# A change to a kernel

A Trainium2 kernel in Tile. Each change is traced through the code before it is run; then its result is given, and at the end why.

## The inputs

From the reference program:

~~~python
D_MODEL = 1024
BATCH = 1
SEQ = 512
DEPTH = 1
CTX_LEN = 256
GRID_W = 64
N_MIXERS = 3
LAYER_TYPES = tuple(i % N_MIXERS for i in range(DEPTH))
N_ATTN = LAYER_TYPES.count(0)
N_S5 = LAYER_TYPES.count(1)
N_HG = LAYER_TYPES.count(2)
DA_HEADS = 8
DA_HEAD_DIM = 64
DA_V_DIM = 2 * DA_HEAD_DIM
Q_BLOCK = 128
ROPE_THETA = 10000.0
S5_GROUP = 16
S5_GROUPS = D_MODEL // S5_GROUP
S5_STATE = 64
HG_HEADS = 8
HG_KEY = D_MODEL // HG_HEADS
HG_VAL = D_MODEL // HG_HEADS
HG_CHUNK = 32
PEER_HEADS = 8
PEER_NKEYS = 128
PEER_EXPERTS = PEER_NKEYS * PEER_NKEYS
PEER_QDIM = 256
PEER_TOPK = 16
PEER_BLOCK = 128
LN_EPS = 1e-5
RMS_EPS = 1e-6
DN_ALPHA = (2 * DEPTH) ** 0.25
DN_BETA = (8 * DEPTH) ** -0.25
kernel_name = "hybrid_diffattn_s5_hgrn2_peer_dit"
F32 = jnp.float32
~~~

The reference program's inputs, by name, type and shape:

~~~text
x: float32 [1, 512, 1024]
c: float32 [1, 1024]
ctx: float32 [1, 256, 1024]
c_ctx: float32 [1024]
ada_w: float32 [1, 1024, 6144]
ada_b: float32 [1, 6144]
ln_g: float32 [1, 2, 1024]
ln_b: float32 [1, 2, 1024]
da_w_in: float32 [1, 1024, 3072]
da_w_out: float32 [1, 1024, 1024]
da_lam_q: float32 [1, 2, 64]
da_lam_k: float32 [1, 2, 64]
da_subln: float32 [1, 128]
s5_lam_re: float32 [0, 2, 64, 64]
s5_lam_im: float32 [0, 2, 64, 64]
s5_log_dt: float32 [0, 2, 64]
s5_b_re: float32 [0, 2, 64, 64, 16]
s5_b_im: float32 [0, 2, 64, 64, 16]
s5_c_re: float32 [0, 2, 64, 16, 64]
s5_c_im: float32 [0, 2, 64, 16, 64]
s5_d: float32 [0, 1024]
s5_w_glu: float32 [0, 1024, 2048]
hg_w_in: float32 [0, 1024, 5120]
hg_w_out: float32 [0, 1024, 1024]
hg_norm: float32 [0, 1024]
hg_lb: float32 [1, 1024]
peer_wq: float32 [1, 1024, 2048]
peer_keys: float32 [1, 2, 128, 128]
peer_u: float32 [1, 16384, 1024]
peer_v: float32 [1, 16384, 1024]
~~~

## The kernel

This version passes the check below. Parts that the changes do not touch are left out, as marked.

~~~python
import math
from contextlib import ExitStack
import numpy as np
import concourse.bass as bass
import concourse.tile as tile
from concourse import mybir
F32 = mybir.dt.float32
FR = mybir.dt.float32r
BF = mybir.dt.bfloat16
HF = mybir.dt.float16
I32 = mybir.dt.int32
U32 = mybir.dt.uint32
AF = mybir.ActivationFunctionType
OP = mybir.AluOpType
AX = mybir.AxisListType
PSUM = bass.MemoryType.PSUM
D = 1024
T = 512
C = 256
S = T + C
KB = D // 128
H = 8
NT = T // 128
E = 16384
TK = 16
DT = 3
TD = DT * 128
SPILL = 48
WITH_CHOICE = {DT: (10, 0), 0: (11, 3), 1: (14, 3), 2: (9, 3)}
WITH_GATES = (2, 2)
HOLD = 3
CH = 16
OB = (2, 1, 2, 2)
GA = 1
GS = 2.0 ** 15
AHEAD = 6
TM = 5
# ... lines 38 to 44 stand in the diff
ADA_FROM = 0.55
ALPHA = 2.0 ** 0.25
LAM_INIT = 0.8 - 0.6 * math.exp(0.0)
def timed(units, start, length=1.0):
    total = max(sum(u[0] for u in units), 1e-9)
    out, done = [], 0.0
    for u in units:
        out.append((start + length * (done + 0.5 * u[0]) / total, u))
        done += u[0]
    return out
def interleave(*streams):
    at = [0] * len(streams)
    late = None
    while True:
        left = [i for i, s in enumerate(streams) if at[i] < len(s)]
        if not left:
            break
        i = min(left, key=lambda i: streams[i][at[i]][0])
        u = streams[i][at[i]][1]
        emit, after = u[1:3]
        if late and len(u) > 3:
            late()
            late = None
        if emit:
            emit()
        if late:
            late()
        late = after
        at[i] += 1
    if late:
        late()
class Pinned:
    def __init__(self, net, engine):
        self.net, self.engine = net, engine
    def __getattr__(self, name):
        def call(*args, **kwargs):
            ins = getattr(self.engine, name)(*args, **kwargs)
            self.net.pin(ins, ins)
            return ins
        return call
class Net:
    def __init__(self, tc, a, out, dump=None, stop=None):
        self.tc, self.nc, self.a, self.out = tc, tc.nc, a, out
        self.dump = dump or {}
        self.stop = stop
    def build(self):
        with ExitStack() as es:
            self.es = es
            tc = self.tc
            self.cp = es.enter_context(tc.tile_pool(name="cp", bufs=1))
            self.pinned = {}
            self.V = Pinned(self, self.nc.vector)
            self.A = Pinned(self, self.nc.scalar)
            self.T = Pinned(self, self.nc.tensor)
            self.P = Pinned(self, self.nc.gpsimd)
            self.consts()
            for phase in (self.attention, self.mix, self.peer):
                phase()
                if self.stop == phase.__name__ or self.stop == "route" and phase == self.peer:
                    break
            if self.stop == "attention":
                self.wh.release()
                self.wpool.release()
                self.onpool.release()
            if self.stop == "mix":
                self.u2p.release()
    def debug(self, name, ap):
        if name in self.dump:
            self.nc.sync.dma_start(self.dump[name], ap)
    def hi_lo(self, hi, lo, src, lo_engine=None, hi_engine=None):
        nc = self.nc
        (hi_engine or nc.scalar).activation(hi, src, AF.Copy)
        return (lo_engine or nc.vector).tensor_tensor(lo, src, hi.bitcast(F32), op=OP.subtract)
    def mm3(self, out, pairs, first=True, last=True):
        nc = self.nc
        n = len(pairs)
        for i, (lh, ll, rh, rl) in enumerate(pairs):
            ins = nc.tensor.matmul(out, lh, rh, start=first and i == 0, stop=False)
            begun = begun if i else ins
            nc.tensor.matmul(out, lh, rl, start=False, stop=False)
# ... lines 125 to 131 left out
    def consts(self):
# ... lines 133 to 143 left out
        self.modc = cp.tile([128, 32], F32, name="modc")
# ... lines 145 to 148 left out
    def attention(self):
        nc, a, tc = self.nc, self.a, self.tc
        self.dram = self.es.enter_context(tc.tile_pool(name="dram", bufs=1, space=bass.MemoryType.DRAM))
        op = self.onpool = tc.alloc_tile_pool(name="on", bufs=1, side="right")
# ... lines 153 to 165 left out
        def load(key):
            for k in range(len(RAW), min(key + 1, 24 + H)):
# ... lines 168 to 171 left out
        def split(key):
            for k in range(len(WU), min(key + 1, 24)):
# ... lines 174 to 178 left out
        self.pw = tc.alloc_tile_pool(name="pw", bufs=1, space=PSUM, reuse_waits="tile")
        qkv_bank = self.long_bank = lambda: self.pw.tile([128, 512], F32, name="qkv", bufs=3)
        FIRST = [(0, T, C), (0, 0, T), (1, 0, T)]
        with tc.tile_pool(name="st", bufs=1) as st, tc.tile_pool(name="stp", bufs=1, space=PSUM) as sp:
# ... lines 183 to 206 left out
            def weights(key):
                load(key)
                self.pin(self.loaded, self.loaded)
            def parted(key):
                hi = wp.tile([128, KB, 128], FR, name="whi", bufs=3)
                lo = wp.tile([128, KB, 128], FR, name="wlo", bufs=3)
                self.hi_lo(hi, lo, RAW[key], V, A)
                WU[key] = (hi, lo)
# ... lines 215 to 246 left out
            def sums(g, *which):
                for i in which:
                    key, lo, m = FIRST[i]
                    if g == 0:
                        BANKS[i] = qkv_bank()
                    hi_, lo_ = WU[key]
                    self.pin(*self.mm3(BANKS[i][:, :m], [(hi_[:, g], lo_[:, g], uh[:, g, lo:lo + m], ul[:, g, lo:lo + m])],
                                       first=g == 0, last=g == KB - 1))
            columns(0)
            tokens(0)
            weights(0)
            columns(1)
            tokens(1)
            weights(1)
            for g in range(2, 4):
                tokens(g)
                columns(g)
            for g in range(KB):
                split_columns(g, 0)
                if g > 0:
                    modulate(g - 1)
                if g > 1:
                    sums(g - 2, 0, 1)
                gains(g, 0)
                if g < 2:
                    keep(8)
                if g == 1:
                    parted(0)
                if g > 1:
                    sums(g - 2, 2)
                split_columns(g, 1)
                if g + 4 < KB:
                    tokens(g + 4)
                    columns(g + 4)
                gains(g, 1)
                if g < 2:
                    keep(16)
                if g > 0:
                    inputs(g - 1)
                if g == 1:
                    parted(1)
            weights(2)
            weights(3)
            SY.dma_start(cosT, a["cosT"])
            SY.dma_start(sinT, a["sinT"])
            modulate(KB - 1)
            sums(KB - 2, 0, 1, 2)
            inputs(KB - 1)
            parted(2)
            sums(KB - 1, 0, 1, 2)
            parted(3)
        ap = es.enter_context(tc.tile_pool(name="ap", bufs=1, reuse_waits="tile"))
        pq = es.enter_context(tc.tile_pool(name="pq", bufs=1, space=PSUM, reuse_waits="tile"))
        sbc = ap.tile([128, D], F32, name="sbc")
        nc.sync.dma_start(sbc, a["c_row"].to_broadcast([128, D]))
        lamt = ap.tile([128, 4, 64], F32, name="sq")
        nc.sync.dma_start(lamt, a["lam"].rearrange("(o a) d -> o a d", o=1).to_broadcast([128, 4, 64]))
        def weigh_second():
            nc.scalar.activation(sbc, sbc, AF.Silu)
            ls = ap.tile([128, 4], F32, name="ls")
            for c in range(2):
                nc.vector.scalar_tensor_tensor(lamt[:, c], lamt[:, c], 1.0, lamt[:, 2 + c], op0=OP.mult, op1=OP.mult,
                                               accum_out=ls[:, c:c + 1])
            nc.scalar.activation(ls[:, 2:4], ls[:, 0:2], AF.Exp)
            nc.vector.tensor_sub(ls[:, 0:1], ls[:, 3:4], ls[:, 2:3])
            nc.vector.tensor_scalar(self.nlam, ls[:, 0:1], -LAM_INIT, None, op0=OP.add)
        self.nlam = self.cp.tile([128, 1], F32, name="nlam")
        KS, QS, VT = {}, {}, {}
        def proj_units(R, name, key, lo, n, parts, pre, after):
            def part(i):
                def go():
                    if i == 0:
                        if pre:
                            pre()
                        split(key)
                        R[name] = qkv_bank()
                    if i == parts - 1:
                        load(key + 3)
                    hi_, lo_ = WU[key]
                    m = KB // parts
                    self.mm3(R[name][:, :n], [(hi_[:, kb], lo_[:, kb], uh[:, kb, lo:lo + n], ul[:, kb, lo:lo + n])
# ... lines 328 to 334 stand in the diff
            return [(cost, part(i), after if i == parts - 1 else None) for i in range(parts)]
        def rope(ps, kf):
            sw = ap.tile([128, T], F32, name="sw")
            for r in range(4):
                nc.scalar.activation(sw[32 * r:32 * r + 32], ps[32 * (r ^ 1):32 * (r ^ 1) + 32], AF.Copy)
            nc.vector.tensor_tensor(kf, ps, cosT, op=OP.mult)
            nc.vector.tensor_tensor(sw, sw, sinT, op=OP.mult)
            return sw
        def qkv_units(h):
# ... lines 344 to 351 stand in the diff
                R["sw"] = rope(R["k"], kf)
            def k_lat_post2():
                kh = R["kh"] = R.get("kh") or ap.tile([128, 2, S], FR, name="kh")
                kf = R["kf"]
                nc.vector.tensor_tensor(kf, kf, R["sw"], op=OP.add)
                self.hi_lo(kh[:, 0, :T], kh[:, 1, :T], kf)
            def k_ctx_part():
                kh = R["kh"] = R.get("kh") or ap.tile([128, 2, S], FR, name="kh")
                self.hi_lo(kh[:, 0, T:], kh[:, 1, T:], R["c"][:, :C])
            def k_ctx_post():
                k_ctx_part()
                k_send()
            def k_send():
                kh = R["kh"]
                for c in range(2):
                    ks = KS[h, c] = ap.tile([128, S], FR, name="ks", bufs=4)
                    for g in range(2):
                        nc.sync.dma_start(ks[64 * g:64 * g + 64].bitcast(F32), kh[64 * c:64 * c + 64, g].bitcast(F32))
            def q_post():
                qf = R["qf"] = ap.tile([128, T], F32, name="kf")
                R["sw"] = rope(R["q"], qf)
            def q_post2():
                qh = ap.tile([128, 2, S], FR, name="kh")
                qf = R["qf"]
                nc.vector.tensor_tensor(qf, qf, R["sw"], op=OP.add)
                nc.scalar.activation(qh[:, 0, :T], qf, AF.Copy, scale=0.125)
                nc.vector.scalar_tensor_tensor(qh[:, 1, :T], qf, 0.125, qh[:, 0, :T].bitcast(F32),
                                               op0=OP.mult, op1=OP.subtract)
                for c in range(2):
                    qs = QS[h, c] = ap.tile([128, 2, T], FR, name="qs", bufs=4)
                    for g in range(2):
                        self.stacked = nc.sync.dma_start(qs[64 * g:64 * g + 64].bitcast(F32),
                                                         qh[64 * c:64 * c + 64, :, :T].bitcast(F32))
            def v_tok(t):
                def go():
                    split(kv[1])
                    if t == 0:
                        for d in range(2):
                            VT[2 * p + d] = ap.tile([128, 2, 6, 128], FR, name="vt", bufs=3)
                    if t % 3 != 1:
                        R["v"] = qkv_bank().rearrange("p (a b) -> p a b", a=2)
                    ps = R["v", t] = R["v"]
                    if t == 5:
                        load(kv[1] + 3)
                    wv = lambda w, kb: w.rearrange("p a b -> p (a b)")[:, (kb % 4) * 256:(kb % 4 + 1) * 256]
                    ts = slice(t * 128, (t + 1) * 128)
                    self.mm3(ps[:, t % 3 % 2], [(uh[:, kb, ts], ul[:, kb, ts], wv(WU[kv[kb // 4]][0], kb), wv(WU[kv[kb // 4]][1], kb))
                                                for kb in range(KB)])
                    if t == 3:
                        split(kv[1] + 1)
                return go
            def v_post(t, n):
                def go():
                    ps = R["v", t]
                    for d in range(2):
                        vt = VT[2 * p + d]
                        self.hi_lo(vt[:, 0, t:t + n], vt[:, 1, t:t + n], ps[:, :n, d * 128:(d + 1) * 128])
                return go
            def vu(t):
                return [(2600, v_tok(t), None), (2600, v_tok(t + 1), v_post(t, 2)), (2600, v_tok(t + 2), v_post(t + 2, 1))]
            def with_post(units, i, post):
                cost, emit, after = units[i]
                units[i] = (cost, emit, lambda: (after and after(), post()))
                return units
            def k_units():
                return (proj_units(R, "k", kk, 0, T, 4, None, k_lat_post)
                        + with_post(proj_units(R, "c", kk, T, C, 2, None, k_ctx_post), 0, k_lat_post2))
            def q_units():
                return proj_units(R, "q", kq, 0, T, 4, None, q_post)
            if h == 0:
                R["c"], R["k"], R["q"] = [BANKS[i] for i in range(3)]
                V0 = with_post(vu(0), 0, q_post2)
                return ([(10, None, x) for x in (k_ctx_part, k_lat_post, k_lat_post2, k_send, q_post)]
# ... lines 425 to 433 stand in the diff
                def go():
                    ps = ST["s", t] = pq.tile([128, 2, S], F32, name="sc")
                    cut = ((0, 512, S), (0, 256, S))
                    for c in range(2):
                        for n0, n1 in zip(cut[c], cut[c][1:]):
                            for v in range(2):
                                nc.tensor.matmul(ps[:, c, n0:n1], QS[h, c][:, v, t * 128:(t + 1) * 128], KS[h, c][:, n0:n1],
                                                 start=v == 0, stop=v == 1)
                return go
            def score_post(t):
                def go():
                    m = ST["m", t] = ap.tile([128, 12], F32, name="m", bufs=4)
                    self.mark = nc.vector.tensor_reduce(m[:, 0:2], ST["s", t], axis=AX.X, op=OP.max, negate=True)
                    for c in range(2):
                        e = ST["e", t, c] = ap.tile([128, S], F32, name=f"e{c}", bufs=2 - c)
                        acc = self.s0[:, t, h:h + 1] if c == 0 else m[:, 3:4]
                        nc.scalar.activation(e, ST["s", t][:, c], AF.Exp, bias=m[:, c:c + 1], scale=1.0, accum_out=acc)
                return go
            def combine(t):
                def go():
                    m, e0, e1 = ST["m", t], ST["e", t, 0], ST["e", t, 1]
                    nc.vector.reciprocal(m[:, 5:6], m[:, 3:4])
                    nc.vector.scalar_tensor_tensor(m[:, 6:7], m[:, 5:6], self.nlam, self.s0[:, t, h:h + 1],
                                                   op0=OP.mult, op1=OP.mult)
                    nc.vector.scalar_tensor_tensor(e0, e1, m[:, 6:7], e0, op0=OP.mult, op1=OP.add)
                return go
            def trans(t, half):
                def go():
                    ps = ST["t", t, half] = pq.tile([128, 3, 128], F32, name="ta", bufs=2)
                    for j in range(3):
                        kb = 3 * half + j
                        nc.tensor.transpose(ps[:, j], ST["e", t, 0][:, kb * 128:(kb + 1) * 128], self.ident)
                return go
            def trans_post(t, half):
                def go():
                    if t % 2 == 0 and half == 0:
                        ST["a", t // 2] = ap.tile([128, 2, 6, 256], FR, name="at", bufs=2)
                    at = ST["a", t // 2]
                    s0 = (t % 2) * 128
                    self.hi_lo(at[:, 0, 3 * half:3 * half + 3, s0:s0 + 128], at[:, 1, 3 * half:3 * half + 3, s0:s0 + 128],
                               ST["t", t, half])
                return go
            def av(q, i):
                def go():
                    if i == 0:
                        ST["o", q] = pq.tile([128, 256], F32, name="ta", bufs=2)
                    at, vt = ST["a", q], VT[h]
                    self.mm3(ST["o", q],
                             [(vt[:, 0, k], vt[:, 1, k], at[:, 0, k], at[:, 1, k]) for k in range(3 * i, 3 * i + 3)],
                             first=i == 0, last=i == 1)
                return go
            def av_post(q):
                def go():
                    qs = slice(256 * q, 256 * q + 256)
                    nc.scalar.activation(self.osc[h][:, qs], ST["o", q], AF.Copy, scale=self.sub02)
                    if q == 0:
                        ST["sq"] = ap.tile([128, T], F32, name="sq")
                    nc.scalar.activation(ST["sq"][:, qs], ST["o", q], AF.Square)
                return go
            def rms():
                ST["ss"] = pq.tile([128, 512], F32, name="ta", bufs=2)
                for t in range(NT):
                    nc.tensor.matmul(ST["ss"][:, t:t + 1], ST["sq"][:, t * 128:(t + 1) * 128], self.ones, start=True, stop=True)
            def rms_post():
                v = ap.tile([128, 3, NT], F32, name="v", bufs=2)
                s0 = self.s0[:, :, h]
                nc.vector.scalar_tensor_tensor(v[:, 0], s0, 1e-6, s0, op0=OP.mult, op1=OP.mult)
                nc.vector.scalar_tensor_tensor(v[:, 0], ST["ss"][:, :NT], 1.0 / 128, v[:, 0], op0=OP.mult, op1=OP.add)
                vi = v.bitcast(I32)
                nc.vector.tensor_scalar(vi[:, 2], vi[:, 0], 1, None, op0=OP.logical_shift_right)
                nc.vector.tensor_scalar(vi[:, 1], vi[:, 2], -1.0, float(0x5f375a00), op0=OP.mult, op1=OP.add)
                for _ in range(3):
                    self.rsqrt_newton(v[:, 1], v[:, 0], v[:, 2])
                ST["r"] = v[:, 1]
            def scale():
                ST["b"] = pq.tile([128, 512], F32, name="ta", bufs=2)
                for t in range(NT):
                    nc.tensor.transpose(ST["b"][:, t * 128:(t + 1) * 128], ST["r"][:, t:t + 1].to_broadcast([128, 128]), self.ident)
            def scale_post():
                nc.vector.tensor_tensor(self.osc[h], self.osc[h], ST["b"], op=OP.mult)
                (waiting.append if self.wh is None else convert)(h)
            out = []
            for t in range(NT):
                out += [(t, score(t), score_post(t)), (t + 0.62, combine(t), None),
                        (t + 1.10, trans(t, 0), trans_post(t, 0)), (t + 1.30, trans(t, 1), trans_post(t, 1))]
            for q in range(2):
                out += [(2 * q + 2.6, av(q, 0), None), (2 * q + 2.7, av(q, 1), av_post(q))]
            out += [(5.2, rms, rms_post), (SCALE if h < H - 1 else 5.5, scale, scale_post)]
            return [(h + 1 + lag - (LAST if h == 7 else 0) + 0.25 * x, (0, e, p, 1)) for x, e, p in sorted(out, key=lambda u: u[0])]
        def ada_units(n0, n1):
            def one(n):
                def go():
                    for k in (n, n + 1):
                        if k < n1 and k not in AW:
                            AW[k] = ap.tile([128, D], F32, name="adw", bufs=2)
                            nc.scalar.dma_start(AW[k], a["ada_b2"][k])
                    ins = nc.vector.scalar_tensor_tensor(AW[n], AW[n], 1.0, sbc, op0=OP.mult, op1=OP.mult,
                                                         accum_out=self.modc[:, n:n + 1])
                    if self.mark:
                        self.behind(ins, self.mark)
                return (1000, None, go)
            return [one(n) for n in range(n0, n1)]
        AW, self.WH, Z = {}, {}, {}
        self.mark = None
        self.wh, waiting = None, []
        def convert(h):
            self.oh[h] = self.wh.tile([128, T], FR, name="oh", bufs=H)
            self.ol[h] = one(FR)
# ... lines 542 to 548 stand in the diff
            nc.vector.tensor_tensor(cols[:, 1], self.sml[:, 57:65], cols[:, 2], op=OP.mult)
            nc.vector.tensor_tensor(cols[:, 1], cols[:, 1], self.modc[:, 8:16], op=OP.add)
        def weigh(h):
            load(24 + h)
            w = RAW[24 + h].rearrange("p a b -> p (a b)")
            nc.vector.tensor_tensor(w, w, sbc, op=OP.mult)
        def split_out(h, pool):
            load(24 + h)
            names, bufs = (("whi", "wlo"), 3) if pool is wp else (("wh", "wl"), EARLY - 3)
            hi, lo = [pool.tile([128, KB, 128], FR, name=x, bufs=bufs) for x in names]
            self.hi_lo(hi, lo, RAW[24 + h])
            self.WH[h] = [x.rearrange("p a b -> p (a b)") for x in (hi, lo)]
            load(min(24 + h + 2, 22 + H))
        def end():
            up.release()
            self.wh = tc.alloc_tile_pool(name="wh", bufs=1, side="right", reuse_waits="tile")
            self.z = []
            for t in range(NT):
                self.z.append(self.wh.tile([128, D], F32, name="z", bufs=NT))
                nc.sync.dma_start(self.z[t], a["x"][t * 128:(t + 1) * 128])
        def early(b, h0, h1):
            def go():
                t, n = divmod(b, 2)
                if h0 == 0:
                    Z[b] = qkv_bank()
                self.project(Z[b], t, n, h0, h1, last=EARLY)
            def post():
                t, n = divmod(b, 2)
                z = self.z[t][:, 512 * n:512 * n + 512]
                o = ap.tile([128, 512], F32, name="kf")
                nc.vector.tensor_tensor(o, Z[b], sbc[:, 512 * n:512 * n + 512], op=OP.mult)
                nc.vector.scalar_tensor_tensor(z, z, ALPHA, o, op0=OP.mult, op1=OP.add)
            return (h1 - h0, go, post if h1 == EARLY else None)
        def late(b):
            def go():
                self.begin(*divmod(b, 2))
            return (H - 1 - EARLY, go, None)
        self.PO = {}
        lag = 0.12
        A, B, G = [], [], []
        for h in range(H):
            if h < 6:
                A += timed(qkv_units(h), h)
            B += attn_units(h)
        G += timed(ada_units(0, 32), ADA_FROM, GATES_AT - ADA_FROM)
        G.append((GATES_AT, (0, gate, None)))
        A += timed(qkv_units(6) + qkv_units(7), 6, 1.5)
        A.append((7.5, (0, None, end)))
        first = []
        for h in range(EARLY):
            first += [lambda h=h: split_out(h, wp if h < 3 else self.wh), lambda h=h: h in waiting and convert(h)]
        A += timed([(1, None, f) for f in first], 7.5, READY_FOR)
# ... lines 601 to 607 stand in the diff
            A.append((EARLY_AT + EARLY_FOR, (0, None, lambda h=h: split_out(h, wp))))
        A += [(LATE_AT, late(b)) for b in range(3)]
        B.sort(key=lambda u: u[0])
        interleave(A, B, G)
        es.close()
        self.debug("s0", self.s0)
        self.debug("modc", self.modc)
    def project(self, out, t, n, h0, h1, first=0, last=H):
        ts, ns = slice(t * 128, (t + 1) * 128), slice(n * 512, n * 512 + 512)
        self.mm3(out, [(self.oh[h][:, ts], self.ol[h][:, ts], self.WH[h][0][:, ns], self.WH[h][1][:, ns])
                       for h in range(h0, h1)], first=h0 == first, last=h1 == last)
    def begin(self, t, n):
        self.PO[t, n] = self.long_bank()
        self.project(self.PO[t, n], t, n, EARLY, H - 1, first=EARLY)
    def row(self, dst, cols, f0, bank, act=None, pe=None):
        act, pe = act or self.nc.scalar, pe or self.nc.tensor
        for f in range(KB):
            if f % 4 == 0:
                t = bank()
            pe.transpose(t[:, (f % 4) * 128:(f % 4 + 1) * 128], cols[:, f0 + f:f0 + f + 1].to_broadcast([128, 128]),
                                self.ident)
            if f % 4 == 3:
                act.activation(dst[:, (f - 3) * 128:(f + 1) * 128], t, AF.Copy)
    def norm_stats(self, pool, src, tag):
        nc = self.nc
        st = pool.tile([128, 2, 6], F32, name=tag + "st", bufs=2)
        for i in range(2):
            nc.vector.bn_stats(st[:, i], src[:, 512 * i:512 * i + 512])
        m = pool.tile([128, 8], F32, name=tag + "m", bufs=2)
        nc.vector.bn_aggr(m[:, 0:2], st.rearrange("p a b -> p (a b)"))
        nc.vector.tensor_scalar(m[:, 2:3], m[:, 1:2], 1e-5, None, op0=OP.add)
        nc.scalar.activation(m[:, 3:4], m[:, 2:3], AF.Sqrt)
        nc.vector.reciprocal(m[:, 4:5], m[:, 3:4])
        self.rsqrt_newton(m[:, 4:5], m[:, 2:3], m[:, 5:6])
        nc.vector.scalar_tensor_tensor(m[:, 6:7], m[:, 0:1], -1.0, m[:, 4:5], op0=OP.mult, op1=OP.mult)
        return m[:, 4:5], m[:, 6:7], m[:, 0:1], m[:, 4:5]
    def mix(self):
        nc, a, tc = self.nc, self.a, self.tc
        es = ExitStack()
        self.u2p = tc.alloc_tile_pool(name="u2p", bufs=1, reuse_waits="tile")
        self.u2h = self.u2p.tile([128, KB, T], FR, name="u2h")
        self.u2l = self.u2p.tile([128, KB, T], FR, name="u2l")
        mx = es.enter_context(tc.tile_pool(name="mx", bufs=1, reuse_waits="tile"))
        ps = es.enter_context(tc.tile_pool(name="mps", bufs=1, space=PSUM, reuse_waits="tile"))
        self.nd = self.dram.tile([NT, 128, D], F32, name="nd")
        self.hd = self.dram.tile([NT, 128, D], F32, name="hd")
        self.keys = self.u2p.tile([128, 2, 128], F32, name="keys")
        nc.sync.dma_start(self.keys, a["keysT"])
        self.Q, self.WQ, W, PQ = {}, {}, {}, {}
        for k in range(4):
            raw = self.WQ[k] = self.wh.tile([128, KB, 128], F32, name=("wh", "wl")[k // 2], bufs=2)
            nc.sync.dma_start(raw.rearrange("p a b -> p (a b)"), a["w_q"][k])
        def product(k, t0, t1):
            if t0 == 0:
                PQ[k] = ps.tile([128, 512], F32, name="b", bufs=2)
            (hi, lo), hs = W[k], slice(128 * t0, 128 * t1)
            self.pin(*self.mm3(PQ[k][:, hs], [(hi[:, kb], lo[:, kb], self.u2h[:, kb, hs], self.u2l[:, kb, hs]) for kb in range(KB)]))
        cols, V, A, PE = self.cols, self.V, self.A, self.T
        M, X, U = {}, {}, {}
        def total(t):
            z = self.z[t]
            for n in range(2):
                if (t, n) not in self.PO:
                    self.begin(t, n)
                self.project(self.PO[t, n], t, n, H - 1, H, first=EARLY)
            st = mx.tile([128, 2, 6], F32, name="st", bufs=4)
            m = M[t] = mx.tile([128, 8], F32, name="m", bufs=4)
            for n in range(2):
                ns = slice(512 * n, 512 * n + 512)
                V.tensor_tensor(z[:, ns], self.PO[t, n], z[:, ns], op=OP.add)
            for n in range(2):
                V.bn_stats(st[:, n], z[:, 512 * n:512 * n + 512])
            V.bn_aggr(m[:, 0:2], st.rearrange("p a b -> p (a b)"))
            V.tensor_scalar(m[:, 2:3], m[:, 1:2], 1e-5, None, op0=OP.add)
            A.activation(m[:, 3:4], m[:, 2:3], AF.Sqrt)
        def normed(t):
            m = M[t]
            V.reciprocal(m[:, 4:5], m[:, 3:4])
            self.rsqrt_newton(m[:, 4:5], m[:, 2:3], m[:, 5:6], V)
            V.scalar_tensor_tensor(m[:, 6:7], m[:, 0:1], -1.0, m[:, 4:5], op0=OP.mult, op1=OP.mult)
# ... lines 688 to 690 left out
        def turned(t):
            pool, name = (self.wpool, "wraw") if t == NT - 1 else (mx, "u")
            u = U[t] = pool.tile([128, KB, 128], F32, name=name, bufs=2)
# ... lines 694 to 704 left out
        def parts(t):
            ts = slice(t * 128, (t + 1) * 128)
            for ks in (slice(0, 4), slice(4, 8)):
                self.hi_lo(self.u2h[:, ks, ts], self.u2l[:, ks, ts], U[t][:, ks], V, A)
# ... lines 709 to 734 left out
        self.u3 = U[3]
# ... lines 736 to 743 left out
    def peer(self):
# ... lines 745 to 757 left out
        self.GR, self.held, self.prepared = {}, [], None
# ... lines 759 to 765 left out
        self.early = [j for j in range(128) if self.spilled(j)]
# ... lines 767 to 771 left out
        self.row(self.g2, self.modc, 24, self.bank, self.A, self.T)
        with tc.tile_pool(name="gt", bufs=1, reuse_waits="tile") as gt:
# ... lines 774 to 792 left out
        self.ahead(len(self.early) - self.done, 0, self.V)
# ... lines 794 to 810 left out
    def ahead(self, n, rows=0, lo_engine=None):
        for i in range(min(n, len(self.early) - self.done)):
            self.split_ahead(self.done + 3, lo_engine)
            self.up(self.early[self.done], self.ready[self.done], self.A)
# ... lines 815 to 818 left out
    def split_ahead(self, n, lo_engine=None):
        while len(self.ready) < min(n, len(self.early)):
            self.ready.append(self.split_up(self.early[len(self.ready)], self.A, lo_engine))
    def bank(self):
        return self.pv.tile([128, 512], F32, name="v", bufs=4)
    def scores(self):
# ... lines 825 to 827 left out
        with tc.tile_pool(name="qp", bufs=1, reuse_waits="tile") as qp:
# ... lines 829 to 842 left out
            def split(k):
                if k < 2 * H:
                    S[k] = [qp.tile([128, KB, 128], FR, name=x, bufs=2) for x in ("qhi", "qlo")]
                    self.A.activation(S[k][0], RAW[k], AF.Copy)
                    (nc.vector if k < 4 else self.P).tensor_tensor(S[k][1], RAW[k], S[k][0].bitcast(F32), op=OP.subtract)
                    load(k + 2 if k > 3 else 16)
            def product(k):
                hi, lo = S[k]
                pq = self.bank()
                self.pin(*self.mm3(pq, [(hi[:, kb], lo[:, kb], self.u2h[:, kb], self.u2l[:, kb]) for kb in range(KB)]))
                Q[k] = qp.tile([128, T], F32, name="q", bufs=2)
                self.A.activation(Q[k], pq, AF.Copy)
            split(2)
            split(3)
            for k in range(2 * H):
# ... lines 858 to 873 left out
                if k == 1:
# ... lines 875 to 881 left out
                    self.ag = self.pes.enter_context(tc.tile_pool(name="ag", bufs=1, side="right", reuse_waits="tile"))
                    self.ug = tc.alloc_tile_pool(name="ug", bufs=1, side="right", reuse_waits="tile")
                    row, skip = self.rows(0), []
                if 3 <= k < 13:
# ... lines 886 to 889 left out
                    if k > 4:
                        self.P.tensor_tensor(skip[t], skip[t], row[step], op=(OP.mult, OP.add)[step])
                        if step:
                            self.P.dma_start(self.hd[t], skip[t])
    def choose(self, t, then=None):
        tiles, rows = WITH_CHOICE[t]
# ... lines 896 to 985 left out
            self.AT[p] = (ug if self.spilled(j) else self.gp).tile([128, 2, TD], F32, name="at", bufs=2)
# ... lines 987 to 1063 left out
    def some(self, end, hold=0):
# ... lines 1065 to 1075 left out
    def down(self):
# ... lines 1077 to 1098 left out
            wh = pool.tile([128, TD], FR, name="wh", bufs=bufs)
            wl = pool.tile([128, TD], FR, name="wl", bufs=bufs)
# ... lines 1101 to 1111 left out
        at = lambda i: min(n0 + (256 - n0) * max(i, 0) // 116, 256)
        row, skip = [], {}
# ... lines 1114 to 1119 left out
        for j in range(128 - TM):
            if at(j - 1) == 256 and not row:
                row += self.rows(1)
                skip[DT] = self.residual(self.ag.tile([128, D], F32, name="gr", bufs=5), DT)
                self.finish(self.ag, row, skip, DT, [self.facc[:, :512], self.facc[:, 512:]])
# ... lines 1125 to 1136 left out
            prepare(j, fp if j > 130 - TM else None)
        for t in range(DT):
            skip[t] = self.residual(fp.tile([128, D], F32, name="h", bufs=3), t)
        for t in range(DT):
            for n in range(2):
                for j in range(128 - TM, 128):
                    accumulate(j, t, (n,))
            self.finish(fp, row, skip, t, acc[t])
        fp.release()
        vp.release()
        ap.release()
    def rows(self, i):
        row = []
        for n in (2 * i, 2 * i + 1):
            row.append(self.ag.tile([128, D], F32, name="gr", bufs=5))
            self.nc.sync.dma_start(row[-1], self.a["ln"][n:n + 1].to_broadcast([128, D]))
        return row
    def residual(self, h, t):
        self.nc.sync.dma_start(h, self.hd[t])
        return h
    def finish(self, fp, row, skip, t, f):
        nc = self.nc
        y = skip[t]
        for i in range(2):
            ns = slice(512 * i, 512 * i + 512)
            gf = fp.tile([128, 512], F32, name="gf", bufs=2)
            nc.vector.tensor_tensor(gf, f[i], self.g2[:, ns], op=OP.mult)
            nc.vector.scalar_tensor_tensor(y[:, ns], y[:, ns], ALPHA, gf, op0=OP.mult, op1=OP.add)
        scale, bias, mean, rstd = self.norm_stats(fp, y, "f")
        for i in range(2):
            ns = slice(512 * i, 512 * i + 512)
            if i == 1 and t != DT - 1:
                nc.scalar.activation(y[:, ns], y[:, ns], AF.Identity, bias=bias, scale=scale)
                nc.gpsimd.tensor_tensor(y[:, ns], y[:, ns], row[0][:, ns], op=OP.mult)
                nc.gpsimd.tensor_tensor(y[:, ns], y[:, ns], row[1][:, ns], op=OP.add)
            else:
                nc.vector.scalar_tensor_tensor(y[:, ns], y[:, ns], mean, row[0][:, ns], op0=OP.subtract, op1=OP.mult)
                nc.vector.scalar_tensor_tensor(y[:, ns], y[:, ns], rstd, row[1][:, ns], op0=OP.mult, op1=OP.add)
            nc.sync.dma_start(self.out[0, t * 128:(t + 1) * 128, ns], y[:, ns])
_OUT = ((1, 512, 1024), "float32")
def layout(x, c, ctx, c_ctx, ada_w, ada_b, ln_g, ln_b, da_w_in, da_w_out, da_lam_q, da_lam_k, da_subln,
           peer_wq, peer_keys, peer_u, peer_v, **unused):
    f = lambda v: np.ascontiguousarray(v)
    r = {}
    x, ctx = x[0], ctx[0]
    r["x"] = f(x)
    r["xT"] = f(x.T.reshape(KB, 128, T).transpose(1, 0, 2))
    r["cxT"] = f(ctx.T.reshape(KB, 128, C).transpose(1, 0, 2))
    r["cT"] = f(np.stack([c[0].reshape(KB, 128).T, c_ctx.reshape(KB, 128).T], axis=-1))
    r["c_row"] = f(c)
    r["ident"] = np.eye(128, dtype=np.float32)
    sml = np.zeros((128, 72), np.float32)
    sml[:, :48] = ada_b[0].reshape(48, 128).T
    sml[:, 48] = da_subln[0]
    sml[:, 49:57] = ln_g[0, 0].reshape(KB, 128).T
    sml[:, 57:65] = ln_b[0, 0].reshape(KB, 128).T
    r["sml"] = sml
    r["w_out"] = f(da_w_out[0])
    r["w_q"] = f(peer_wq[0].reshape(KB, 128, 16, 128).transpose(2, 1, 0, 3).reshape(16, 128, D))
    r["keysT"] = f(peer_keys[0].transpose(2, 0, 1))
    r["peer_u"], r["peer_v"] = f(peer_u[0]), f(peer_v[0])
    r["u_t"] = f(peer_u[0].reshape(128, 64, 2, KB, 128).transpose(1, 4, 2, 3, 0).reshape(64, 128, 2 * D))
    r["v_t"] = f(peer_v[0].reshape(128, 64, 2 * D).transpose(1, 0, 2))
    r["ln"] = f(np.stack([ln_g[0, 0], ln_b[0, 0], ln_g[0, 1], ln_b[0, 1]]))
    r["iota"] = np.tile(np.repeat(np.arange(128, dtype=np.float16), 2), (128, 1))
    k = np.arange(TK)
    r["kst"] = np.tile(np.stack([np.where(k < 4, 16 * k, 48 + 4 * k), k]).astype(np.float32), (128, 1, 1))
    r["lam"] = f(np.concatenate([da_lam_q[0], da_lam_k[0]], axis=0))
    r["ada_a"] = f(ada_w[0][:, :2048].reshape(KB, 128, 2, KB, 128).transpose(3, 1, 0, 2, 4).reshape(KB, 128, 2048))
    r["ada_b2"] = f(ada_w[0][:, 2048:].T.reshape(32, 128, D))
    inv = (np.float32(10000.0) ** (-np.arange(16, dtype=np.float32) / np.float32(16))).astype(np.float32)
    row = np.repeat(np.arange(T // 64, dtype=np.float32), 64)
    col = np.tile(np.arange(64, dtype=np.float32), T // 64)
    ang = np.concatenate([row[:, None] * inv, col[:, None] * inv], axis=-1)
    cos, sin = np.cos(ang).T, np.sin(ang).T
    r["cosT"] = f(np.tile(cos, (4, 1)).astype(np.float32))
    r["sinT"] = f(np.concatenate([-sin, sin, -sin, sin], axis=0).astype(np.float32))
    w = da_w_in[0].reshape(KB, 128, 3, H, 128)
    wqk = w[:, :, :2].reshape(KB, 128, 2, H, 2, 32, 2).transpose(2, 3, 1, 0, 4, 6, 5).reshape(2, H, 128, D)
    wv = w[:, :, 2].reshape(2, 4, 128, 4, 256).transpose(3, 0, 2, 1, 4).reshape(4, 2, 128, D)
# ... lines 1217 to 1223 stand in the diff
    a = {n: nc.dram_tensor(f"in_{n}_dram", v.shape, mybir.dt.from_np(v.dtype), kind="ExternalInput").ap()
         for n, v in arrays.items()}
    out = nc.dram_tensor("out_0_dram", _OUT[0], F32, kind="ExternalOutput").ap()
    with tile.TileContext(nc) as tc:
        Net(tc, a, out, dump, stop).build()
def kernel(**inputs):
    import concourse.bacc as bacc
    from concourse.bass_utils import run_bass_kernel_spmd
    nc = bacc.Bacc("TRN2", target_bir_lowering=False, num_devices=1)
    arrays = layout(**{n: np.asarray(v) for n, v in inputs.items()})
    program(nc, arrays)
    r = run_bass_kernel_spmd(nc, [{f"in_{n}_dram": v for n, v in arrays.items()}], core_ids=[0])
    return r.results[0]["out_0_dram"]
~~~

## The check

Each version is built for the chip and then run in the instruction-level simulator with its race detector on. The run must end, and the outputs must be finite and agree with the reference within bounds. A version can fail by a data race, a semaphore race, a deadlock, NaN or inf, wrong values, a read of memory that it has not written, or a refusal by the build. The simulator fills memory that was never written with NaN and refuses most reads of bytes that still belong to an earlier tile. Tile gives a tile its slot at its first write; tiles of one tag take their slots in the order in which the code first writes them, while other ready work may be reordered; a deadlock over slots is found when the kernel is built.

## Change 1, to the kernel above

~~~diff
--- before.py
+++ after.py
@@ -38,7 +38,7 @@
 QT = 1
 LAST = 0.2
 EARLY = 5
-EARLY_AT, EARLY_FOR, READY_FOR, LATE_AT = 7.8, 1.4, 0.4, 9.25
+EARLY_AT, EARLY_FOR, READY_FOR, LATE_AT = 7.62, 1.58, 0.4, 9.25
 GATES_AT = 7.9
 SCALE = 8.0
 WARM = 28
@@ -328,7 +328,7 @@
                                               for kb in range(i * m, (i + 1) * m)], first=i == 0, last=i == parts - 1)
                     if i == 0:
                         split(key + 1)
-                    if i == 2 and key in (1, 7, 13, 21):
+                    if i == 2 and key in (1, 7, 13, 19):
                         split(key + 2)
                 return go
             cost = 3 * KB * 0.42 * n / parts
@@ -344,8 +344,6 @@
             p, odd = divmod(h, 2)
             kk, kq = (6 * p + 5, 6 * p + 4) if odd else (6 * p, 6 * p + 1)
             kv = (6 * p + 2, 6 * p + 3)
-            if p == 3:
-                (kk, kq), kv = ((21, 20) if odd else (18, 19)), (22, 23)
             R = {}
             def k_lat_post():
                 kf = R["kf"] = ap.tile([128, T], F32, name="kf")
@@ -425,9 +423,9 @@
                         + with_post(V0, 1, weigh_second))
             if odd:
                 U = q_units() + with_post(k_units(), 0, q_post2)
-                return U + vu(0) + vu(3) if p == 3 else vu(3) + U
+                return vu(3) + U
             U = k_units() + q_units()
-            return U + [(10, None, q_post2)] if p == 3 else U + with_post(vu(0), 0, q_post2)
+            return U + with_post(vu(0), 0, q_post2)
         def attn_units(h):
             ST = {}
             def score(t):
@@ -542,7 +540,7 @@
             self.hi_lo(self.oh[h], self.ol[h], self.osc[h])
         def gate():
             nc.vector.tensor_tensor(self.modc, self.modc, self.adab[:, 16:48], op=OP.add)
-            self.row(sbc, self.modc, 0, qkv_bank)
+            self.row(sbc, self.modc, 0, lambda: pq.tile([128, 512], F32, name="ta", bufs=2))
             cols = self.cols
             nc.vector.tensor_scalar(cols[:, 2], self.modc[:, 16:24], 1.0, None, op0=OP.add)
             nc.vector.tensor_tensor(cols[:, 0], self.sml[:, 49:57], cols[:, 2], op=OP.mult)
@@ -601,7 +599,7 @@
         P = []
         for b in range(0, 2 * NT, 3):
             g = range(b, min(b + 3, 2 * NT))
-            P += [early(i, 0, 3) for i in g] + [early(i, 3, EARLY) for i in g]
+            P += [early(i, h, h + 1) for h in range(EARLY) for i in g]
         A += timed(P, EARLY_AT, EARLY_FOR)
         for h in range(EARLY, H):
             G.append((8.2 + 0.2 * (h - EARLY), (0, None, lambda h=h: weigh(h))))
@@ -1217,7 +1215,7 @@
     units = []
     for p in range(4):
         even, odd, v = [wqk[1, 2 * p], wqk[0, 2 * p]], [wqk[0, 2 * p + 1], wqk[1, 2 * p + 1]], [wv[p, 0], wv[p, 1]]
-        units += even + v + odd if p < 3 else even + odd + v
+        units += even + v + odd
     r["w_qkv"] = f(np.stack(units))
     return r
 def program(nc, arrays, dump=None, stop=None):
~~~

### Trace

1. The diff, hunk by hunk.
- `EARLY_AT, EARLY_FOR` go from 7.8, 1.4 to 7.62, 1.58: emission times only.
- The extra `split(key + 2)` moves from key 21 to 19: tags `whi`/`wlo`, 3 slots.
- `qkv_units` drops its `p == 3` index override: weights 18 to 23.
- The return lists of heads 6 and 7 take the order of the other pairs: `vt`, `qs`, `ks`, `kh`, `kf`, `qkv`.
- `gate` takes its two banks from `pq` tag `ta` instead of `qkv`.
- `P` is cut into one-head pieces: `Z[b]`, `qkv`, `oh`, `WH`.
- `layout` stacks pair 3 as `even + v + odd`.

2. Do the weight indices still meet the stacked data? For p=3, `even` is [k6, q6] at 18, 19; `v` is at 20, 21; `odd` is [q7, k7] at 22, 23. The code gives head 6 kk=18, kq=19, head 7 kk=23, kq=22, and kv=(20, 21). All six agree, so the data are right.

3. Does any split overwrite weights still needed? `split` proceeds in key order. The q6 part 0 splits 20; part 2 splits 21, which needs the slot of 18, last read by head 6's `c` parts, emitted earlier. `v_tok(3)` ends with `split(22)`, taking 19's slot after q6. Part 0 of q7 runs `split(23)`, taking 20's slot after `v_tok(5)`. With key 23, `split(24)` stops at `min(key + 1, 24)`. No waiting reader stands after its own overwriter.

4. Raw loads: `v_tok(5)` asks for 24, q7 for 25, k7 for 26. Up to 23 is split by then, so 24, 25 and 26 are all pending. The old order likewise reached 26 at `v_tok(5)` with 23 split. The slot count is in left-out lines. Were it two, load 26 would wait for `split_out(0)`, which follows head 7's `k_send` in emission. `split_out(0)` reads RAW[24] and writes the `whi` slot of 21; neither depends on `k_send` or on load 26. No cycle follows from the printed lines.

5. Slots of `vt` (3), `qs` and `ks` (4). A unit of T columns totals 24 x 0.42 x 512 = 5161, C 2580, each `vu` 7800; heads 6 and 7 sum to about 41404 over 6 to 7.5.
- First `v_post`: end of 12902 + 5200, about 6.66. VT[6] takes VT[3]'s slot and VT[7] takes VT[4]'s. Head 4's last `av` is at 5.12 + 0.25 x 4.7 = 6.295, so it is emitted before.
- `vu(3)` ends about 7.03; head 6's first `av` is at 7.77. All six token blocks exist.
- QS[7] is written about 7.26 in QS[5]'s slots; head 5's last score is at 6.87. KS[7] comes near 7.5, also after it, and head 7's first score is at 7.92.

6. Is `k_ctx_post` of head 7 now behind `end`? It is the `after` of A's last product unit, before `(7.5, (0, None, end))`. `interleave` runs `if late: late()` before `late = after`, so it goes first even if no B unit flushes it. All readers of `uh` and `ul` are emitted before `up.release()`. The next unit then runs `end` before `split_out(0)` needs `self.wh`.

7. Does the earlier `P` start before its operands? A is walked in list order and is not sorted. The ten `first` units run to 7.88, then `P` units 0 to 6 (7.64 to 7.877) follow in a burst. So `split_out` and `convert` for heads 0 to 4 precede them. Head 4's `scale` is at 5.12 + 2.0 = 7.12, so head 4 is in `waiting` when its converter runs. Each WH[h] and oh[h] is written before it is read.

8. Accumulation. `P` holds 8 x 5 = 40 units of cost 1. Group 0 is units 0 to 14: h=0 opens Z[0], Z[1], Z[2] with `first=h0 == first`; h=1 to 3 continue; h=4 makes `h1 == EARLY`, closing each and attaching `post`. The three groups interleave in three different banks. The Trainium skill's PSUM page says a first matmul clears bits only over its own bank, so no sum is cut. The middle group (units 15 to 29) holds Z[3] to Z[5], the last Z[6] and Z[7].

9. Slots at the group change: unit 12's `post` is emitted after unit 13, so Z[0] is read before unit 15 asks for Z[3]; 13 and 14 follow likewise. The `late(b)` banks come at 9.25, after unit 39 at 9.18. Rotation closes.

10. Could `post` read `sbc` before `gate` writes it? Unit 12 is at 7.62 + 1.58 x 12.5/40 = 8.114; `gate` is at 7.9. The last `ada_units` entry, which reads the old `sbc`, is at about 7.79. Both orders hold. Z[0] to Z[2] fill all three `qkv` slots at 7.9, and their release needs `sbc`; that hazard would exist on `qkv`, but `gate` no longer asks there.

11. So does `gate` block on `ta`? Just before 7.9 stands head 6's `trans(2, 0)` at 7.12 + 0.25 x 3.1 = 7.895. `gate` is a three-element unit, so `len(u) > 3` is false and that `trans_post` is still pending. The `av(0)` tile was read after 7.795, `trans(1, 1)` earlier. One slot is therefore free: the first row tile takes it, ACT copies it to `sbc`, and it is released. The second can take that slot, or `trans(2, 0)`'s once its `trans_post` runs. That post reads its own PSUM tile and writes `at`; nothing in it needs `gate`. No `o` tile is open, as `av(1, 0)` comes at 8.27. No cycle forms.

12. Space and legality. `ta` already holds [128, 512] fp32 in `rms` and `scale`, one 2 KiB bank. `sc` is 6144 bytes, 3 banks; `qkv` 3, `ta` 2: 8 in all, unchanged. The transposes write a PSUM bank by TensorE and ScalarE copies it out, as PSUM access rules allow.

13. Weighing. No fault was found. The riskiest new access is `gate`'s pair of `ta` tiles while `trans_post` is pending; `act.activation(dst[...], t, AF.Copy)` frees the first tile without needing anything later. What remains open is the left-out raw-tile count, whose final demand is unchanged. The forecast is that the version passes.

Verdict before the run: it passes the check (chance of passing: 86 in 100).

### Result

The version passed the check.

## Why change 1 passed

A near version deadlocked:

~~~text
DeadlockException: Deadlock detected!
Tile wh_4181 (needed by I-4182, InstDMACopy from kernel.py::657) is waiting for a slot of tag 'wh' (without tag= or offset=, a tile's tag is its name) of pool 'wh' (bufs=2); all of that tag's slots are held by wh_3614, wh_3650.
Tile wl_4185 (needed by I-4186, InstDMACopy from kernel.py::657) is waiting for a slot of tag 'wl' (without tag= or offset=, a tile's tag is its name) of pool 'wh' (bufs=2); all of that tag's slots are held by wl_3615, wl_3651.
[cut]
~~~

From that version to this one:

~~~diff
--- before.py
+++ after.py
@@ -541,5 +541,5 @@
         def gate():
             nc.vector.tensor_tensor(self.modc, self.modc, self.adab[:, 16:48], op=OP.add)
-            self.row(sbc, self.modc, 0, qkv_bank)
+            self.row(sbc, self.modc, 0, lambda: pq.tile([128, 512], F32, name="ta", bufs=2))
             cols = self.cols
             nc.vector.tensor_scalar(cols[:, 2], self.modc[:, 16:24], 1.0, None, op0=OP.add)
~~~

The riskiest place is `gate`, at `GATES_AT = 7.9`. The early units emitted before it (0 to 6, at 7.64 to 7.877) have already opened `Z[0]`, `Z[1]` and `Z[2]`. Those hold all three slots of tag `qkv` (`bufs=3`).

Each is released only after its `post`, which reads `sbc`: `nc.vector.tensor_tensor(o, Z[b], sbc[...])`. That `post` comes after `gate` in the code, so it needs the `sbc` that `gate` writes. With `self.row(sbc, self.modc, 0, qkv_bank)`, `gate` in turn waits for a `qkv` slot: a cycle.

The line that prevents it is `lambda: pq.tile([128, 512], F32, name="ta", bufs=2)`. There the tiles ahead are the `av(0)` and `trans(2, 0)` tiles of head 6, and their readers need nothing from `gate`.

The near version differs in this line alone and deadlocked at build. Its message names `wh`/`wl`, the tags of the `mix` load `raw = self.WQ[k] = self.wh.tile(...)`. The holders are likely the weights of heads 3 and 4, waiting for blocked early units. The `qkv` entry is not in the printed part.

The kernel before change 1 kept `qkv_bank` safely, since only `Z[0]` was open by 7.9. The rule (a slot frees only after its tile's last access) comes from the code and the Tile slot rule.

On a chip. No chip run of this version is shown, and a pass in the simulator leaves that open.

The trace in hindsight. The forecast was right. Steps 10 and 11 decided it: step 10 found the three full `qkv` slots and the `sbc` dependence, and step 11 showed that `ta` frees itself.

Step 6 says "before `split_out(0)` needs `self.wh`". Head 0 uses `wp`; the first user of `self.wh` after `end`, which itself allocates the `z` tiles there, is `convert(0)`.

Step 7 says that `split_out` and `convert` for heads 0 to 4 precede the `P` units. `convert(4)` is still pending as an `after` when unit 0, a three-element unit, emits its product, so it is emitted after unit 0. Unit 0 reads only head 0, so the conclusion of the step stands.

Step 9 says "unit 12's `post` is emitted after unit 13". Unit 12 is at 8.114 and unit 13 at 8.153, while head 5's `scale`, a four-element unit, is at 6.12 + 0.25 x 8.0 = 8.12. Its `late()` therefore emits the post before unit 13. The ordering conclusion stands.

Step 4 rested on the left-out raw-tile count and step 6 on the left-out contents of `up`. The result settles that neither blocks the build or the simulator run.

To carry over. When accumulators are opened earlier in a shared slot tag, check whether the code that produces what their readers need also asks for a slot of that tag; here `gate` draws from a tag whose holders do not wait for it.
